# A change to a kernel

A Trainium2 kernel in Tile. Each change is traced through the code before it is run; then its result is given, and at the end why.

## The inputs

From the reference program:

~~~python
D_MODEL = 2048
BATCH = 1
SEQ = 1024
DEPTH = 1
CHUNK = 64
MIX_WIDTH = D_MODEL
ATT_WIDTH = MIX_WIDTH // 2
HG_WIDTH = MIX_WIDTH - ATT_WIDTH
ATT_HEAD_DIM = 128
ATT_HEADS = ATT_WIDTH // ATT_HEAD_DIM
ATT_LEFT_CHUNKS = 8
ATT_BAND = ATT_LEFT_CHUNKS + 1
MAX_REL = 128
HG_EXPAND = 128
HG_HEADS = HG_WIDTH // HG_EXPAND
HG_KDIM = HG_EXPAND
HG_FDIM = HG_HEADS * HG_KDIM
HG_VDIM = HG_WIDTH // HG_HEADS
IN_SPLITS = (ATT_WIDTH, ATT_WIDTH, ATT_WIDTH, ATT_WIDTH, HG_FDIM, HG_FDIM, HG_WIDTH, HG_WIDTH)
IN_COLS = sum(IN_SPLITS)
EPS = 1e-6
kernel_name = "hymba_chunkattn_hgrn2_adaln_block"
_drawn_inputs = setup_inputs
def setup_inputs(seed: int = 0) -> dict:
    key = jax.random.key(seed)
    ks = jax.random.split(key, 16)
    D = D_MODEL
    f32 = jnp.float32
    nrm = lambda k, s: jax.random.normal(k, s, f32)
    return {
        "x": nrm(ks[0], (BATCH, SEQ, D)),
        "c": nrm(ks[1], (BATCH, D)),
        "norm_g": 1.0 + 0.1 * nrm(ks[2], (DEPTH, D)),
        "w_ada": nrm(ks[3], (DEPTH, D, 3 * D)) * D ** -0.5,
        "b_ada": 0.01 * nrm(ks[4], (DEPTH, 3 * D)),
        "w_in": nrm(ks[5], (DEPTH, D, IN_COLS)) * D ** -0.5,
        "q_norm_g": 1.0 + 0.1 * nrm(ks[6], (DEPTH, ATT_HEAD_DIM)),
        "k_norm_g": 1.0 + 0.1 * nrm(ks[7], (DEPTH, ATT_HEAD_DIM)),
        "rel_bias": 0.5 * nrm(ks[8], (DEPTH, ATT_HEADS, 2 * MAX_REL + 1)),
        "lower_bounds": nrm(ks[9], (DEPTH + 1, HG_FDIM)),
        "hg_norm_g": 1.0 + 0.1 * nrm(ks[10], (DEPTH, HG_VDIM)),
        "w_out": nrm(ks[11], (DEPTH, MIX_WIDTH, D)) * MIX_WIDTH ** -0.5,
    }
def setup_inputs(seed=0):
    import zlib
    import numpy as np
    out = dict(_drawn_inputs(seed))
    spreads = {}
    factors = {'b_ada': 5.985, 'q_norm_g': 8.0, 'k_norm_g': 8.0, 'rel_bias': 3.522, 'lower_bounds': 2.916}
    for name, (base, spread) in spreads.items():
        noise = np.random.default_rng([zlib.crc32(name.encode()), seed]).standard_normal(out[name].shape)
        drawn = base * np.exp(spread * noise) if base else spread * noise
        out[name] = __import__('jax').numpy.asarray(drawn.astype(out[name].dtype))
    for name, factor in factors.items():
        out[name] = (out[name] * factor).astype(out[name].dtype)
    return out
~~~

## The kernel

This version passes the check below. Parts that the changes do not touch are left out, as marked.

~~~python
from contextlib import ExitStack
import concourse.bass as bass
import concourse.tile as tile
from concourse import mybir
from concourse._compat import with_exitstack
F32 = mybir.dt.float32
F32R = mybir.dt.float32r
BF16 = mybir.dt.bfloat16
I32 = mybir.dt.int32
U8 = mybir.dt.uint8
AF = mybir.ActivationFunctionType
OP = mybir.AluOpType
AX = mybir.AxisListType
PSUM = bass.MemoryType.PSUM
DRAM = bass.MemoryType.DRAM
T = 1024
D = 2048
NT = T // 128
NK = D // 128
HW = 1024
NH = 8
EPS = 1e-6
MARGIN = 0.15
def free_size(ap):
    n = 1
    for d in ap.shape[1:]:
        n *= d
    return n
def in_psum(ap):
    return getattr(ap, "space", None) == PSUM
def pe_cost(what, out, *ins, **kw):
    n = free_size(out)
    if what == "transpose" or ins[0].dtype == F32R:
        return max(0.108, n / 2400 + 0.002)
    return max(0.108, n / 600 + 0.005)
def dve_cost(what, out, *ins, **kw):
    n = max([free_size(out)] + [free_size(a) for a in ins[:1] if hasattr(a, "shape")])
    if what == "reciprocal":
        return 0.07 + n * 0.0063
    fast = what in ("tensor_copy", "tensor_scalar", "memset") and not any(
        in_psum(a) for a in (out,) + ins[:1] if hasattr(a, "shape"))
    return 0.085 + n * (0.00053 if fast else 0.00105)
def act_cost(what, out, *ins, **kw):
    n = 0.1 + free_size(out) * 0.00084
    return n + 0.1 * (hasattr(kw.get("scale"), "shape") + hasattr(kw.get("bias"), "shape") + ("accum_out" in kw))
def pool_cost(what, out, *ins, **kw):
    return 0.25 + free_size(out) * (0.166 if kw.get("op") == OP.pow else 0.0024)
class Stream:
    def __init__(self):
        self.t = 0.0
class Engine:
    cur = None
    def __init__(self, eng, main, cost):
        self.eng, self.main, self.cost, self.free = eng, main, cost, 0.0
    def __getattr__(self, op):
        f = getattr(self.eng, op)
        def issue(*a, **kw):
            st = Engine.cur or self.main
            start = max(self.free, st.t if st is not self.main else self.main.t)
            self.free = start + self.cost(op, *a, **kw)
            if st is not self.main:
                st.t = self.free + 0.13
            if self.cost is pe_cost:
                self.main.t = self.free
            return f(*a, **kw)
        return issue
NEG = -1.0e30
FMIN = 1.0e-9
NBIG = 14
POOLED = (2, 3, 6, 7)
GATEPACE = 5.0
OUTPACE = 20.0
FIRSTHALF = {4: ((0, 1), (1, 1)), 5: ((2, 1), (3, 1)), 6: ((4, 1),), 7: tuple((k, 0) for k in range(5, 10)),
             8: ((10, 0), (11, 0)), 9: ((12, 1), (13, 0), (14, 1), (15, 0))}
MODAT = {(2, 2): (1, 3, 5, 9, 12), (2, 1): (5, 9, 12), (1, 1): (1, 2, 4), (1, 2): (1, 2, 3, 4, 6)}
@with_exitstack
def tile_hymba(ctx, tc, x, c, norm_g, w_ada, b_ada, w_in, q_norm_g, k_norm_g, rel_bias,
# ... lines 78 to 89 left out
    const = ctx.enter_context(tc.tile_pool(name="const", bufs=1))
    hp = ctx.enter_context(tc.tile_pool(name="hp", bufs=32))
    wp = ctx.enter_context(tc.tile_pool(name="wp", bufs=3))
    big = ctx.enter_context(tc.tile_pool(name="big", bufs=NBIG))
    sm = ctx.enter_context(tc.tile_pool(name="sm", bufs=1))
    pj = ctx.enter_context(tc.tile_pool(name="pj", bufs=4, space=PSUM))
    mx_ctx = tc.tile_pool(name="mx", bufs=1, space=PSUM)
    mx = mx_ctx.__enter__()
    dr = ctx.enter_context(tc.tile_pool(name="dr", bufs=1, space=DRAM))
    ctx.enter_context(tc.manual_schedule())
    main = Stream()
    V, A = Engine(nc.vector, main, dve_cost), Engine(nc.scalar, main, act_cost)
    P, PE = Engine(nc.gpsimd, main, pool_cost), Engine(nc.tensor, main, pe_cost)
    DMA = nc.sync
    def T4(name, shape=(128, 1024), dt=F32):
        return big.tile(list(shape), dt, tag="t4", name=name)
    def MA(name, shape=(128, 1024)):
        return mx.tile(list(shape), F32, tag="ma", name=name)
    def MH(name, shape=(128, 1024)):
        return mx.tile(list(shape), F32, tag="mh", name=name)
    jp = const.tile([128, 128], I32, name="jp")
    P.iota(jp, pattern=[[1, 128]], base=0, channel_multiplier=-1)
    ident = const.tile([128, 128], F32, name="ident")
    V.tensor_scalar(ident, jp, 0.0, None, op0=OP.is_equal)
    ones = const.tile([128, 1], F32, name="ones")
    V.memset(ones, 1.0)
    onesr = const.tile([128, 1], F32R, name="onesr")
    A.activation(onesr, ones, AF.Copy)
    mhalf = const.tile([128, 16], F32, name="mhalf")
    V.memset(mhalf, -0.5)
    R_B, R_N, R_L, R_C, R_Q, R_K, R_H = 0, 48, 64, 80, 96, 97, 98
    cols = const.tile([128, 128], F32, name="cols")
    cact = const.tile([128, 16, 32], F32, name="cact")
    gcol = const.tile([128, 4], F32, name="gcol")
    rows = T4("rows", (128, 128))
    V.memset(rows, 0.0)
    rel = sm.tile([8, 257], F32, tag="PT", name="rel")
# ... lines 127 to 135 left out
    for half in range(2):
        for t in range(NT):
            xh.append(hp.tile([128, 1024], F32, tag="h", name=f"x{half}_{t}"))
# ... lines 139 to 142 left out
    def ada_steps(ks):
        nd = 8 // len(ks)
        return [range(d, d + nd) for d in range(0, NK, nd)]
    ada_list = [(ks, ds) for ks in groups for ds in ada_steps(ks)]
    ada_w = []
    def ada_load():
        if ada_list:
            ks, ds = ada_list.pop(0)
            ws = []
            for j in (0, D):
                w = T4("wada", (128, len(ds), len(ks) * 128))
                DMA.dma_start(w, wada_v[:, ds[0]:ds[-1] + 1, j + ks[0] * 128:j + ks[-1] * 128 + 128])
                ws.append(w)
            ada_w.append(ws)
    ada_acc = []
    def ada_part(ks, p, ds):
# ... lines 159 to 161 left out
        if ds[0] == 0:
            ada_acc.append(T4("adaacc", (128, 4, 256)))
        acc = ada_acc[-1]
        for i in (1, 0) if g == 0 else (1,):
            for n, d in enumerate(ds):
                dc = n % 4
                PE.matmul(p[32 * dc:32 * dc + 32, (1 - i) * c:(2 - i) * c], cact[:, d, :], ws[i][:, n, :],
                          start=(g == 0 and d < 4 and i == 1), stop=(d >= NK - 4),
                          tile_position=(0, 32 * dc), skip_group_check=True)
        for n, d in enumerate(ds if g else ()):
            w, cc = ws[0][:, n, :], cth[:, d:d + 1]
            if n in POOLED:
# ... lines 174 to 176 left out
                else:
                    A.activation(w, w, AF.Copy, scale=cc)
                    P.tensor_tensor(a, a, w, op=OP.add)
                continue
            a = acc[:, n % 2, 0:c]
            if d < 2:
                V.tensor_scalar(a, w, cc, None, op0=OP.mult)
            else:
                V.scalar_tensor_tensor(a, w, cc, a, op0=OP.mult, op1=OP.add)
        if ds[-1] == NK - 1:
            A.activation(acc[:, 2, 0:c], p[:, 0:c], AF.Copy)
# ... lines 188 to 193 left out
    def ada_cols(ks, p):
        acc = ada_acc.pop(0)
        n = len(ks)
        for i in range(2 * n):
            PE.matmul(p[:, i:i + 1], acc[:, 2 * (i // n), (i % n) * 128:(i % n + 1) * 128], ones,
                      start=(i == 0 and ks[0] == 0), stop=True, skip_group_check=True)
    shcol = const.tile([128, 16], F32, name="shcol")
    sccol = const.tile([128, 16], F32, name="sccol")
    hhi, hlo = [], []
    def make_h(ks, p):
# ... lines 204 to 207 left out
        if e < NK:
            V.memset(pm, 0.0)
        V.scalar_tensor_tensor(sc, sc, 1.0, cols[:, R_N + a:R_N + e], op0=OP.add, op1=OP.mult)
        for k in ks:
            hhi.append(hp.tile([128, 1024], F32R, tag="h", name=f"hh{k}"))
            hlo.append(hp.tile([128, 1024], F32R, tag="h", name=f"hl{k}"))
        for k in ks:
            a = T4("hf")
            V.tensor_scalar(a, xT[k], sccol[:, k:k + 1], shcol[:, k:k + 1], op0=OP.mult, op1=OP.add)
            for s in (slice(512, 1024), slice(0, 512)):
                A.activation(hhi[k][:, s], xT[k][:, s], AF.Identity, scale=sccol[:, k:k + 1], bias=shcol[:, k:k + 1])
                V.tensor_sub(hlo[k][:, s], a[:, s], hhi[k][:, s].bitcast(F32))
    xss = const.tile([128, NT, 2], F32, name="xss")
    xrs = const.tile([128, NT], F32, name="xrs")
    xT = [T4(f"xT{k}") if k >= 14 else hp.tile([128, 1024], F32, tag="h", name=f"xT{k}") for k in range(NK)]
    def x_squares(t):
        junk = T4("junk", (128, 2, 1024), BF16)
        A.activation(junk[:, 0], xh[t], AF.Square, accum_out=xss[:, t, 0:1])
        A.activation(junk[:, 1], xh[NT + t], AF.Square, accum_out=xss[:, t, 1:2])
    def x_rstd(t):
        r = xrs[:, t:t + 1]
        V.tensor_add(r, xss[:, t, 0:1], xss[:, t, 1:2])
        V.tensor_scalar(r, r, 1.0 / D, EPS, op0=OP.mult, op1=OP.add)
        P.tensor_tensor(r, r, mhalf[:, 0:1], op=OP.pow)
    def x_scale(t):
        for half in range(2):
            a = xh[half * NT + t]
            V.tensor_scalar(a, a, xrs[:, t:t + 1], None, op0=OP.mult)
    def x_transpose(th, k, eng):
        p = pj.tile([128, 512], F32, tag="pj", name="xTp")
        for t in range(4):
            PE.transpose(p[:, t * 128:(t + 1) * 128],
                         xh[(k // 8) * NT + 4 * th + t][:, (k % 8) * 128:(k % 8 + 1) * 128], ident)
        o = xT[k][:, th * 512:(th + 1) * 512]
        if eng is V:
            V.tensor_copy(o, p)
        else:
            A.activation(o, p, AF.Copy)
# ... lines 246 to 250 left out
    for t in range(NT):
# ... lines 252 to 255 left out
        if t == 6:
            cp = MH("cp")
            PE.transpose(cp[:, :128], rows, ident)
            V.tensor_copy(cols, cp[:, :128])
            V.tensor_scalar(gcol[:, 0:1], cols[:, R_Q:R_Q + 1], 128.0 ** -0.5, None, op0=OP.mult)
            V.tensor_copy(gcol[:, 1:2], cols[:, R_K:R_K + 1])
            V.tensor_scalar(gcol[:, 2:3], cols[:, R_H:R_H + 1], 0.5, None, op0=OP.mult)
            cth = const.tile([128, 16], F32, name="cth")
            A.activation(cth, cols[:, R_C:R_C + 16], AF.Tanh, scale=0.5)
            V.scalar_tensor_tensor(cth, cth, 1.0, cols[:, R_C:R_C + 16], op0=OP.add, op1=OP.mult)
            V.tensor_scalar(cth, cth, 0.5, None, op0=OP.mult)
            V.tensor_copy(cact[:, :, 0], cth)
        for k, eng in FIRSTHALF.get(t, ()):
# ... lines 269 to 276 left out
    def mod(g):
        ks = groups[g]
        p = pm if g else psC[:, 1, :]
        for ds in ada_steps(ks):
            ada_part(ks, p, ds)
            ada_load()
            yield
        ada_cols(ks, p)
        make_h(ks, p)
        yield
    gates = []
    class Weights:
        def __init__(self, specs):
            self.specs, self.raw, self.t, self.nd, self.ns = specs, {}, {}, 0, 0
        def dma(self, n):
            while self.nd < min(n + 1, len(self.specs)):
                src, ks, cs = self.specs[self.nd]
                raw = wp.tile([128, 2, 256], F32, tag="wraw", name="wraw", bufs=4)
                r = raw.rearrange("p a b -> p (a b)").rearrange("p (k c) -> p k c", k=len(ks))
                runs, i = [], 0
                while i < len(cs):
                    j = i + 1
                    while j < len(cs) and cs[j] - cs[j - 1] == cs[i + 1] - cs[i]:
                        j += 1
                    runs.append((i, j, cs[i], cs[i + 1] - cs[i] if j > i + 1 else 128))
                    i = j
                for i, j, c0, step in runs:
                    if step == 128 and ks[-1] == ks[0] + len(ks) - 1:
                        DMA.dma_start(r[:, :, i * 128:j * 128], src[:, ks[0]:ks[-1] + 1, c0:c0 + (j - i) * 128])
                        continue
# ... lines 307 to 316 left out
        def split(self, n):
            n = min(n, len(self.specs) - 1)
            self.dma(n)
            while self.ns <= n:
                raw = self.raw.pop(self.ns)
                hi = wp.tile([128, 2, 256], F32R, tag="whi", name="whi")
                lo = wp.tile([128, 2, 256], F32R, tag="wlo", name="wlo")
                A.activation(hi, raw, AF.Copy)
                V.tensor_sub(lo, raw, hi.bitcast(F32))
                self.t[self.ns] = (hi, lo)
                self.ns += 1
        def get(self, n):
            self.split(n)
            return self.t[n]
    def nat_unit(o, ahi, alo, t, w, i, k, first):
        hi, lo = w
        ts = slice(t * 128, (t + 1) * 128)
        last = k == NK - 1
        PE.matmul(o, ahi[:, ts], hi[:, i, :], start=(k == 0 and first), stop=False, skip_group_check=True)
        PE.matmul(o, ahi[:, ts], lo[:, i, :], start=False, stop=False, skip_group_check=True)
        PE.matmul(o, alo[:, ts], hi[:, i, :], start=False, stop=last, skip_group_check=True)
    def wide_unit(o, ahi, alo, t, w, k):
        hi, lo = (a.rearrange("p a b -> p (a b)") for a in w)
        ts = slice(t * 128, (t + 1) * 128)
        PE.matmul(o, ahi[:, ts], hi, start=(k == 0), stop=False)
        PE.matmul(o, ahi[:, ts], lo, start=False, stop=False)
        PE.matmul(o, alo[:, ts], hi, start=False, stop=(k == NK - 1))
    def tr_unit(o, k, h, w, i, cs):
        hi, lo = w
        ts = slice(h * 512, (h + 1) * 512)
        PE.matmul(o, hi[:, i, cs], hhi[k][:, ts], start=(k == 0), stop=False)
        PE.matmul(o, lo[:, i, cs], hhi[k][:, ts], start=False, stop=False)
        PE.matmul(o, hi[:, i, cs], hlo[k][:, ts], start=False, stop=(k == NK - 1))
    def rstd(ss, n, tag):
        r = sm.tile([128, n], F32, tag=tag, name=tag, bufs=2)
        V.tensor_scalar(r, ss, 1.0 / 128.0, EPS, op0=OP.mult, op1=OP.add)
        P.tensor_tensor(r, r, mhalf[:, :n], op=OP.pow)
        return r
    lb = const.tile([128, 8], F32, name="lb")
    la = const.tile([128, 8], F32, name="la")
    lh = const.tile([128, 16], F32, name="lh")
    l01 = const.tile([128, 16], F32, name="l01")
    lm = const.tile([128, 8], F32, name="lm")
    masks = const.tile([128, 3, 128], U8, name="masks")
    Amat = const.tile([128, 8, 128], F32, name="Amat")
    def tables():
# ... lines 363 to 370 left out
        V.tensor_mul(la, l01[:, 8:16], lm)
        V.tensor_scalar(la, la, 0.5, None, op0=OP.mult)
        V.tensor_add(lb, lb, la)
        V.tensor_scalar(lh[:, 0:8], la, -0.5, None, op0=OP.mult)
        V.tensor_scalar(lh[:, 8:16], la, 0.5, None, op0=OP.mult)
        tmp = T4("mtmp", (128, 4, 128))
        xt, xs, xf, up = tmp[:, 0, :].bitcast(I32), tmp[:, 1, :].bitcast(I32), tmp[:, 2, :], tmp[:, 3, :]
        P.iota(xt, pattern=[[1, 128]], base=0, channel_multiplier=0)
# ... lines 379 to 381 left out
        V.tensor_tensor(xs, xs, xt, op=OP.bitwise_xor)
        V.tensor_copy(xf, xs)
        V.tensor_scalar(up, jp, 0.0, None, op0=OP.is_ge)
        V.scalar_tensor_tensor(masks[:, 0, :], xf, 8.0, up, op0=OP.is_lt, op1=OP.mult)
        V.scalar_tensor_tensor(masks[:, 2, :], xf, 16.0, up, op0=OP.is_ge, op1=OP.mult)
        V.scalar_tensor_tensor(up, xf, 8.0, up, op0=OP.is_ge, op1=OP.mult)
        V.scalar_tensor_tensor(masks[:, 1, :], xf, 16.0, up, op0=OP.is_lt, op1=OP.mult)
        yield
        done.add("tables")
    done = set()
    active = []
    def spawn(gen):
        st = Stream()
        st.t = PE.free
        active.append((gen, st))
    def run_ready():
        again = True
        while again:
            again = False
            for e in list(active):
                gen, st = e
                if st.t + MARGIN > PE.free:
                    continue
                Engine.cur = st
                r = next(gen, "end")
                Engine.cur = main
                if r == "end":
                    active.remove(e)
                elif r is not None:
                    st.t = PE.free + 0.2
                    if r not in done:
                        continue
                again = True
    def need(flag):
        while flag not in done:
            yield flag
    def evac_vi(sa, sh, ps, t):
        A.activation(sa["v"][:, t, :], ps[:, 0:128], AF.Copy)
        A.activation(sh["v"][:, t, :], ps[:, 128:256], AF.Copy)
    def evac_all(sa, sh, ps, t):
        if "v" not in sa:
            sa["v"], sh["v"] = T4("v", (128, 8, 128)), T4("v", (128, 8, 128))
            sa["qk"] = [T4("qk", (128, 4, 256)) for _ in range(2)]
        V.tensor_copy(sa["qk"][t // 4][:, t % 4, :], ps[:, 0:256])
        if ps.shape[-1] == 512:
            evac_vi(sa, sh, ps[:, 256:512], t)
    def evac_z(st, ps, i):
        if i == 0:
            st["z"] = T4("z")
        z = st["z"][:, i * 512:(i + 1) * 512]
        A.activation(z, ps, AF.Tanh, scale=0.5)
        V.scalar_tensor_tensor(z, z, 1.0, ps, op0=OP.add, op1=OP.mult)
    def att_mix(h, st, direct):
        junk = sm.tile([128, 128], BF16, tag="junk", name="junk", bufs=2)
        qhi = qlo = khi = klo = nb = None
        def half(b):
            n = st["qk"][b]
            ss = sm.tile([128, 4, 2], F32, tag="qkss", name="qkss", bufs=2)
            for t in range(4):
                for j in range(2):
                    A.activation(junk, n[:, t, j * 128:(j + 1) * 128], AF.Square, accum_out=ss[:, t, j:j + 1])
                if t % 2:
                    yield
            r = rstd(ss.rearrange("p a b -> p (a b)"), 8, "qkr")
            yield
            if h and b == 0:
                yield from need(("att", h - 1))
            nonlocal qhi, qlo, khi, klo, nb
            if b == 0:
                nb = sm.tile([128, 256], F32, tag="nb", name="nb")
                DMA.dma_start(nb, bass.AP(tensor=rdr.tensor, offset=rdr.offset + h * 384, ap=[[1, 128], [1, 256]]))
            n = n.rearrange("p t (j c) -> p (t j) c", j=2)
            V.tensor_mul(n, n, r.unsqueeze(2).to_broadcast([128, 8, 128]))
            yield
            p = MA("qkT")
            for j in range(2):
                for t in range(4):
                    PE.transpose(p[:, (4 * j + t) * 128:(4 * j + t + 1) * 128], n[:, 2 * t + j, :], ident)
            if b == 0:
                qhi, qlo, khi, klo = (T4("qkT", dt=F32R) for _ in range(4))
            s = slice(512 * b, 512 * b + 512)
            for j, (hi, lo) in enumerate(((qhi, qlo), (khi, klo))):
                o = p[:, 512 * j:512 * j + 512]
                A.activation(hi[:, s], o, AF.Copy, scale=gcol[:, j:j + 1])
                V.scalar_tensor_tensor(lo[:, s], o, gcol[:, j:j + 1], hi[:, s].bitcast(F32),
                                       op0=OP.mult, op1=OP.subtract)
            st["qk"][b] = None
            yield
        yield from half(0)
        V.memset(nb[0:64, 0:64], NEG)
        for i in range(NT):
            if i == 4:
                yield from need(("qk", h))
                yield from half(1)
            j0 = max(0, i - 4)
            n = i - j0 + 1
            w = n * 128
            p = MA("att")
            qs = slice(i * 128, (i + 1) * 128)
            m = sm.tile([128, 4], F32, tag="mstat", name="mstat", bufs=3)
            Pt = sm.tile([128, 640], F32, tag="P", name="P")
            if w == 640:
                S = p.rearrange("p (a b) -> p a b", a=2)[:, :, 0:320]
                parts = [(0, 0, 320), (512, 320, 640)]
                near = p[:, 512 + 64:512 + 320]
                Pv = Pt.rearrange("p (a b) -> p a b", a=2)
            else:
                S = p[:, 0:w]
                parts = [(0, 0, w)]
                near = p[:, max(0, w - 256):w]
                Pv = Pt[:, 0:w]
            for o, a, e in parts:
                ks = slice(j0 * 128 + a, j0 * 128 + e)
                o = p[:, o:o + e - a]
                PE.matmul(o, qhi[:, qs], khi[:, ks], start=True, stop=False)
                PE.matmul(o, qhi[:, qs], klo[:, ks], start=False, stop=False)
                PE.matmul(o, qlo[:, qs], khi[:, ks], start=False, stop=True)
            if i >= 4:
                V.memset(p[64:128, 0:64], NEG)
            V.tensor_add(near, near, nb[:, 0:min(w, 256)][:, ::-1])
            V.tensor_reduce(m[:, 0:1], S, axis=AX.XY if w == 640 else AX.X, op=OP.max, negate=True)
            A.activation(Pv, S, AF.Exp, bias=m[:, 0:1], accum_out=m[:, 1:2])
            V.reciprocal(m[:, 2:3], m[:, 1:2])
            V.tensor_scalar(Pt[:, 0:w], Pt[:, 0:w], m[:, 2:3], None, op0=OP.mult)
            yield
            for j in range(n):
                PE.transpose(p[:, j * 128:(j + 1) * 128], Pt[:, j * 128:(j + 1) * 128], ident)
            PT = sm.tile([128, 640], F32, tag="PT", name="PT")
            A.activation(PT[:, 0:w], p[:, 0:w], AF.Copy)
            yield
            if i == 6:
                yield from need(("v", h))
            if i == 0:
                oT = T4("oT")
            o = p[:, 640:768]
            for j in range(n):
                PE.matmul(o, st["v"][:, j0 + j, :], PT[:, j * 128:(j + 1) * 128], start=(j == 0),
                          stop=(j == n - 1))
            A.activation(oT[:, qs], o, AF.Copy)
            yield
        done.add(("att", h))
        yield from need(("z", h))
        V.scalar_tensor_tensor(oT, oT, 0.5, st["z"], op0=OP.mult, op1=OP.mult)
        finish(h, oT, direct)
        yield
    O = {}
    OA = {}
    def half_tile(j):
        if j % 2 == 0:
            OA["half"] = hp.tile([128, 1024], F32, tag="h", name="oah")
        return OA["half"][:, (j % 2) * 512:(j % 2) * 512 + 512]
    def out_sums(j, a11, a12, a21, a22):
        y, z = (hp.tile([128, 1024], F32, tag="h", name=n) for n in ("oay", "oaz"))
        a7 = half_tile(j)
        V.tensor_add(y[:, 512:1024], a21, a22)
        V.tensor_add(y[:, 0:512], a11, a22)
        V.tensor_add(z[:, 0:512], a11, a12)
        V.tensor_sub(z[:, 512:1024], a21, a11)
        V.tensor_sub(a7, a12, a22)
        OA[j] = {1: y[:, 0:512], 2: y[:, 512:1024], 3: a11, 4: a22, 5: z[:, 0:512], 6: z[:, 512:1024], 7: a7}
    def finish(kt, oT, direct):
        if direct:
            O[kt] = oT
            if len(O) == 2:
                a, b = O[NH - 1], O[2 * NH - 1]
                out_sums(NH - 1, a[:, 0:512], b[:, 0:512], a[:, 512:1024], b[:, 512:1024])
        else:
            DMA.dma_start(odr[slot[kt]], oT)
    def hg_evac_qf(h, st):
        st["Q"], st["K"], st["F"] = T4("hgQ"), T4("hgK"), T4("hgF")
    def hg_bank_q(st, ps, i):
        q = st["Q"][:, i * 512:(i + 1) * 512]
        A.activation(q, ps, AF.Tanh, scale=0.5)
        V.scalar_tensor_tensor(q, q, 1.0, ps, op0=OP.add, op1=OP.mult)
    def hg_bank_f(st, ps, i):
        A.activation(st["F"][:, i * 512:(i + 1) * 512], ps, AF.Tanh, scale=0.5)
    def hg_mix(h, st, direct):
        yield from need("tables")
        Q, K, F = st["Q"], st["K"], st["F"]
        V.tensor_scalar(K, F, lh[:, h:h + 1], lh[:, 8 + h:9 + h], op0=OP.mult, op1=OP.add)
        yield
        V.tensor_scalar(F, F, la[:, h:h + 1], lb[:, h:h + 1], op0=OP.mult, op1=OP.add)
        yield
        V.tensor_scalar(F, F, FMIN, None, op0=OP.max)
        yield
        Dt, Rt = T4("hgD"), T4("hgR")
        ti = sm.tile([128, 256], F32, tag="hgT", name="hgT", bufs=2)
        d8, f8, q8, k8, r8 = (a.rearrange("p (n j) -> p n j", j=8) for a in (Dt, F, Q, K, Rt))
        V.tensor_copy(d8[:, :, 2:5:2], f8[:, :, 3:5])
        V.tensor_mul(d8[:, :, 1:6:4], d8[:, :, 2:5:2], f8[:, :, 2:6:3])
        yield
        V.tensor_mul(d8[:, :, 0:7:6], d8[:, :, 1:6:4], f8[:, :, 1:7:5])
        V.tensor_mul(d8[:, :, 7], d8[:, :, 6], f8[:, :, 7])
        p4 = ti[:, 0:128]
        V.tensor_mul(p4, d8[:, :, 0], f8[:, :, 0])
        yield
        for a, e in ((0, 3), (4, 8)):
            for n in (0, 64):
                V.reciprocal(r8[:, n:n + 64, a:e], d8[:, n:n + 64, a:e])
                yield
        V.tensor_mul(q8[:, :, 0:3], q8[:, :, 0:3], r8[:, :, 0:3])
        yield
        V.tensor_mul(q8[:, :, 4:8], q8[:, :, 4:8], d8[:, :, 4:8])
        yield
# ... lines 586 to 591 left out
        def take(j, p):
            for rows, ts in ([(slice(a, a + 32), slice(a, a + 32)) for a in range(0, 128, 32)] if j < 2 else
                             [(slice(0, 64), slice(0, 128)), (slice(64, 128), slice(64, 128))]):
                m = masks[rows, j, ts].unsqueeze(1)
                V.copy_predicated(Amat[rows, :, ts], m.to_broadcast([m.shape[0], 8, m.shape[-1]]), p[rows, :, ts])
        def level(p, w):
            for n in range(8):
                for a in range(0, 128, w):
                    s = slice(n * 128 + a, n * 128 + a + w)
                    PE.matmul(p[a:a + w, n, a:a + w], K[:, s], Q[:, s], start=True, stop=True,
                              skip_group_check=True, tile_position=(0, a))
# ... lines 603 to 653 left out
        KN = T4("hgKN", (128, 8, 128))
        A.activation(KN.rearrange("p a b -> p (a b)")[:, :896], pk[:, :896], AF.Copy)
        yield
        yield from need(("v", NH + h))
        v = st["v"]
        pu = MH("hgU", (128, 8, 128))
# ... lines 660 to 662 left out
        S = T4("hgS", (128, 8, 128))
        V.tensor_copy(S[:, 1, :], pu[:, 0, :])
        for n in range(1, 7):
            V.scalar_tensor_tensor(S[:, n + 1, :], S[:, n, :], dec[:, n:n + 1], pu[:, n, :],
                                   op0=OP.mult, op1=OP.add)
        yield
        po = MH("hgo", (128, 8, 128))
# ... lines 670 to 675 left out
        ss = sm.tile([128, 8], F32, tag="hgss", name="hgss", bufs=2)
        junk = sm.tile([128, 128], BF16, tag="junk", name="junk", bufs=2)
# ... lines 678 to 682 left out
        yield
        on = T4("hgon", (128, 8, 128))
        V.tensor_mul(on, po, r.unsqueeze(2).to_broadcast([128, 8, 128]))
        yield
        pt = MH("hgoT")
        for n in range(8):
            PE.transpose(pt[:, n * 128:(n + 1) * 128], on[:, n, :], ident)
        yield
        yield from need(("z", h))
        oT = T4("oT")
        V.scalar_tensor_tensor(oT, pt, gcol[:, 2:3], st["z"], op0=OP.mult, op1=OP.mult)
        finish(NH + h, oT, direct)
        done.add(("hg", h))
        yield
    def gate_gen():
        w2 = T4("wadag", (128, 2, 512))
        steps = [(g, j, d) for g in range(2) for j in range(2) for d in range(NK)]
        def load(n):
            g, j, d = steps[n]
            c0 = 2 * D + g * 1024 + j * 512
            DMA.dma_start(w2[:, n % 2, :], wada_v[:, d, c0:c0 + 512])
        load(0)
        load(1)
        for n, (g, j, d) in enumerate(steps):
            Engine.cur.t = max(Engine.cur.t, PE.free) + GATEPACE
            yield
            if j == d == 0:
                acc = T4("gacc")
            a, w, cc = acc[:, j * 512:(j + 1) * 512], w2[:, n % 2, :], cth[:, d:d + 1]
            if d == 0:
                V.tensor_scalar(a, w, cc, None, op0=OP.mult)
            else:
                V.scalar_tensor_tensor(a, w, cc, a, op0=OP.mult, op1=OP.add)
            if n + 2 < len(steps):
                load(n + 2)
            if j == 1 and d == 8:
                row = T4("brow", (1, 1024))
                DMA.dma_start(row, b_ada[:, 2 * D + g * 1024:2 * D + (g + 1) * 1024])
            if j == 1 and d == NK - 1:
                yield
                V.tensor_add(acc[0:1, :], acc[0:1, :], row)
                DMA.dma_start(gdr[g], acc)
        wait(10.0)
        yield
        yield from wout_gen()
    def wout_gen():
        for q in range(2):
            a, hi, lo = T4("gl"), T4("ghi", dt=F32R), T4("glo", dt=F32R)
            DMA.dma_start(a, gdr[q])
            A.activation(hi, a, AF.Copy)
            V.tensor_sub(lo, a, hi.bitcast(F32))
            yield
            p = MA("gb")
            for s in (slice(0, 512), slice(512, 1024)):
                PE.matmul(p[:, s], onesr.to_broadcast([128, 128]), hi[:, s], start=True, stop=False)
                PE.matmul(p[:, s], onesr.to_broadcast([128, 128]), lo[:, s], start=False, stop=True)
            gate = T4("gateb")
            A.activation(gate, p, AF.Copy)
            gate = gate.rearrange("p (a b) -> p a b", a=2)
            yield
            for j in range(NH):
                r1, r2 = T4("wor", (128, 2, 512)), T4("wor", (128, 2, 512))
                for r, e in ((r1, 2 * j), (r2, 2 * j + 1)):
                    DMA.dma_start(r.rearrange("p a b -> p (a b)"), wout_v[:, order[e], q * 1024:(q + 1) * 1024])
                wait(OUTPACE)
                yield
                V.tensor_mul(r1, r1, gate)
                yield
                V.tensor_mul(r2, r2, gate)
                yield
                b11, b12, b21, b22 = r1[:, 0, :], r1[:, 1, :], r2[:, 0, :], r2[:, 1, :]
                for ma, mb, fa, fb in ((1, 3, (V.tensor_add, b11, b22), (V.tensor_sub, b12, b22)),
                                       (4, 6, (V.tensor_sub, b21, b11), (V.tensor_add, b11, b12))):
                    o = T4("wos", (128, 2, 512))
                    fa[0](o[:, 0, :], *fa[1:])
                    yield
                    fb[0](o[:, 1, :], *fb[1:])
                    wait(2.0)
                    yield
                    DMA.dma_start(wdr[q, ma - 1, j], o[:, 0, :])
                    DMA.dma_start(wdr[q, mb - 1, j], o[:, 1, :])
                    if ma == 1:
                        DMA.dma_start(wdr[q, 1, j], b11)
                        DMA.dma_start(wdr[q, 4, j], b22)
                V.tensor_add(b21, b21, b22)
                wait(2.0)
                yield
                DMA.dma_start(wdr[q, 6, j], b21)
    def wait(us):
        Engine.cur.t = max(Engine.cur.t, PE.free) + us
    def b_(h, *blocks):
        return [i * HW + h * 128 for i in blocks]
    slices = []
    for h in range(NH):
        al = [("all", h, 0), ("all", h, 1)] if h else []
        slices += al + [("qf", h, 0), ("zz", h, 0)] if h < NH - 1 else [("qf", h, 0)] + al + [("zz", h, 0)]
    order = []
    for h in range(NH):
        order += [h, NH + h]
    slot = {kt: i for i, kt in enumerate(order)}
    specs, first = [], {}
# ... lines 784 to 794 left out
    W = Weights(specs)
    st_att = [dict() for _ in range(NH)]
    st_hg = [dict() for _ in range(NH)]
    st = st_att[0]
    W.dma(1)
    W.dma(3)
    m = mod(0)
    for k in range(NK):
        if k in (2, 4, 8, 12, 13)[:4]:
            next(m)
        if k == (2, 4, 8, 12, 13)[4]:
            W.split(0)
            next(m)
        x_transpose(1, k, A if k % 2 else V)
    bank = [pj.tile([128, 512], F32, tag="pj", name="pjn") for _ in range(4)]
    bank += [psB[:, 0, :], psB[:, 1, :], psC[:, 0, :], psC[:, 1, 0:256]]
    rrev = sm.tile([8, 384], F32, tag="P", name="rrev")
    V.memset(rrev, 0.0)
    V.tensor_scalar(rrev[:, 0:256], rel[:, 1:257], rel[:, 256:257], None, op0=OP.subtract)
    rdr = dr.tile([8, 384], F32, name="rdr")
    DMA.dma_start(rdr, rrev)
    gdr = dr.tile([2, 128, 1024], F32, name="gdr")
    odr = dr.tile([14, 128, 1024], F32, name="odr")
    wdr = dr.tile([2, 7, NH, 128, 512], F32, name="wdr")
    for g, ks in enumerate(groups):
        m = mod(g + 1) if g + 1 < len(groups) else None
        at = MODAT[len(ks), len(groups[g + 1])] if m else ()
        units = [(k, t) for k in ks for t in ((7, 4, 5, 6, 0, 1, 2, 3) if m else (7, 6, 5, 4, 0, 1, 2, 3))]
        for u, (k, t) in enumerate(units):
            if u in at:
                next(m)
            w = W.get(k)
            if t < 7:
                wide_unit(bank[t], hhi[k], hlo[k], t, w, k)
            else:
                nat_unit(bank[7], hhi[k], hlo[k], 7, w, 0, k, True)
            if t == 5 and k < NK - 1:
                W.split(k + 1)
                W.dma(k + 4)
            if t == 1 and k == NK - 2:
                W.split(k + 2)
                W.dma(k + 5)
            if k == NK - 1:
                for t_ in {6: (7, 6), 4: (5, 4)}.get(t, (t,) if t < 4 else ()):
                    evac_all(st, st_hg[0], bank[t_], t_)
    done.add(("qk", 0))
    spawn(att_mix(0, st, False))
    spawn(tables())
    def ahead(n, u):
        if u == 0:
            W.dma(n + 4)
            W.split(n + 2)
    def reload_o(j):
        oa, ob = (odr[slot[order[i]]] for i in (2 * j, 2 * j + 1))
        x_ = hp.tile([128, 1024], F32, tag="h", name="oax")
        r = T4("orl")
        DMA.dma_start(x_[:, 0:512], oa[:, 0:512])
        DMA.dma_start(x_[:, 512:1024], ob[:, 512:1024])
        DMA.dma_start(r[:, 0:512], ob[:, 0:512])
        DMA.dma_start(r[:, 512:1024], oa[:, 512:1024])
        out_sums(j, x_[:, 0:512], r[:, 0:512], r[:, 512:1024], x_[:, 512:1024])
    CHAIN = ((2, 0, True), (3, 1, True), (4, 0, False), (5, 1, False), (1, 0, True), (6, 1, True), (7, 0, False))
    steps = [(q, m, j) for q in range(2) for m, _, _ in CHAIN for j in range(NH)]
    raws, wsp, asp = {}, {}, {}
    def right_dma(n):
        for i in range(len(raws), min(n + 1, len(steps))):
            q, m, j = steps[i]
            raws[i] = wp.tile([128, 512], F32, tag="wraw", name="wraw", bufs=4)
            DMA.dma_start(raws[i], wdr[q, m - 1, j])
    def right_split(n):
        right_dma(n)
        for i in range(len(wsp), min(n + 1, len(steps))):
            hi = wp.tile([128, 512], F32R, tag="whi", name="whi")
            lo = wp.tile([128, 512], F32R, tag="wlo", name="wlo")
            A.activation(hi, raws[i], AF.Copy)
            V.tensor_sub(lo, raws[i], hi.bitcast(F32))
            wsp[i] = (hi, lo)
    def left_split(n):
        for i in range(len(asp), min(n + 1, len(steps))):
            _, m, j = steps[i]
            while j not in OA:
                PE.free += 0.5
                run_ready()
            hl = T4("ahl", (128, 2, 512), F32R)
            A.activation(hl[:, 0, :], OA[j][m], AF.Copy)
            V.tensor_sub(hl[:, 1, :], OA[j][m], hl[:, 0, :].bitcast(F32))
            asp[i] = hl
    later, stores = None, []
    def res(name):
        t = [hp.tile([128, 2, 512], F32, tag="h", name=name) if i < 1 else T4(name, (128, 2, 512)) for i in range(2)]
        return [t[u // 2][:, u % 2, :] for u in range(4)]
    for sl in slices:
        kind, h, half = sl
        sa, sh = st_att[h], st_hg[h]
        ps = [pj.tile([128, 512], F32, tag="pj", name="pj") for _ in range(4)]
        if kind == "all":
            for k in range(NK):
                n = first[sl] + k
                w = W.get(n)
                for u in range(4):
# ... lines 895 to 899 left out
            if half == 0:
                spawn(att_mix(h, sa, h == NH - 1))
            else:
                done.update((("qk", h), ("v", h), ("v", NH + h)))
        else:
            if sl == slices[0]:
                rest = MH("rest", (128, 256))
            for kk in range(8):
# ... lines 908 to 924 left out
                if sl == slices[0]:
# ... lines 926 to 930 left out
                    if last:
                        evac_vi(sa, sh, rest, 7)
                        done.update((("v", 0), ("v", NH)))
                if sl == slices[-1] and kk >= 1:
                    reload_o(kk - 1)
                if sl == slices[-1] and kk >= 6:
                    right_dma(2 * kk - 10)
                    right_split(kk - 6)
# ... lines 939 to 941 left out
            if kind == "qf":
                spawn(hg_mix(h, sh, h == NH - 1))
            else:
                done.add(("z", h))
        run_ready()
    xs = {}
    def load_x(i, q, r, c, u):
        t, c0 = 4 * (r - 1) + u, q * 1024 + (c - 1) * 512
        xs[i] = T4("xs", (128, 512))
        DMA.dma_start(xs[i], x_v[:, t, c0:c0 + 512])
    def store(q, r, c, u, y):
        t, c0 = 4 * (r - 1) + u, q * 1024 + (c - 1) * 512
        DMA.dma_start(out_v[:, t, c0:c0 + 512], y)
    def finals(q, C):
        todo = [("22", u) for u in range(4)] + [(k_, u) for u in range(4) for k_ in ("v+", "v-", "21", "12", "11")]
        need_x = [e for e in todo if e[0] in BLOCK]
        late = []
        for i in range(2):
            load_x(i, q, *BLOCK[need_x[i][0]], need_x[i][1])
        nx = 0
        for k_, u in todo:
            yield
            v = C["v"][u]
            if k_ == "v+":
                V.tensor_add(v, v, C["21"][u])
            elif k_ == "v-":
                V.tensor_sub(v, v, C["12"][u])
            else:
                if nx + 2 < len(need_x):
                    load_x(nx + 2, q, *BLOCK[need_x[nx + 2][0]], need_x[nx + 2][1])
                y = v if k_ == "11" else C[k_][u]
                V.tensor_add(y, y, xs.pop(nx))
                nx += 1
                if k_ in ("21", "12"):
                    late.append((q, *BLOCK[k_], u, y))
            if len(late) > 1:
                store(*late.pop(0))
        yield
        for a in late:
            yield
            store(*a)
        yield
    BLOCK = {"11": (1, 1), "12": (1, 2), "21": (2, 1), "22": (2, 2)}
    banks = [[pj.tile([128, 512], F32, tag="pj", name="pjo") for _ in range(4)], None]
    n = 0
    for q in range(2):
        C = {}
        for m, s_, fresh in CHAIN:
            if s_ == 1 and banks[1] is None:
                mx_ctx.__exit__(None, None, None)
                po_ = ctx.enter_context(tc.tile_pool(name="po", bufs=4, space=PSUM))
                banks[1] = [po_.tile([128, 512], F32, tag="po", name="po") for _ in range(4)]
            for j in range(NH):
                for u in range(4):
                    if u == 0:
                        right_dma(n + 4)
                        right_split(n + 2)
                    if u == 2:
                        left_split(n + 2)
                    right_split(n)
                    left_split(n)
                    (whi, wlo), hl = wsp[n], asp[n]
                    b = banks[s_][u]
                    ts = slice(u * 128, (u + 1) * 128)
                    first, last = fresh and j == 0, j == NH - 1
                    PE.matmul(b, hl[:, 0, ts], whi, start=first, stop=False, skip_group_check=True)
                    PE.matmul(b, hl[:, 0, ts], wlo, start=False, stop=False, skip_group_check=True)
                    PE.matmul(b, hl[:, 1, ts], whi, start=False, stop=last, skip_group_check=True)
                    run_ready()
                    if last:
                        if m == 2:
                            if u == 0:
                                C["v"] = res("cv")
                            A.activation(C["v"][u], b, AF.Copy, scale=-1.0)
                        elif m == 3:
                            V.tensor_add(C["v"][u], C["v"][u], b)
                        elif m in (4, 5):
                            k_ = {4: "21", 5: "12"}[m]
                            if u == 0:
                                C[k_] = res("c" + k_)
                            A.activation(C[k_][u], b, AF.Copy)
                        elif m == 1:
                            if u == 0:
                                C["22"] = res("c22")
                            v, c21, c12 = C["v"][u], C["21"][u], C["12"][u]
                            V.tensor_add(C["22"][u], v, b)
                            if u == 3:
                                later = finals(q, C)
                        elif m == 6:
                            y = C["22"][u]
                            V.tensor_add(y, y, b)
                            stores.append((q, 2, 2, u, y))
                        else:
                            y = C["v"][u]
                            V.tensor_add(y, y, b)
                            stores.append((q, 1, 1, u, y))
                            if q == 1:
                                store(*stores.pop(0))
                    elif m in (6, 7) and u in (1, 3):
                        next(later, None)
                        if stores and u == 3:
                            store(*stores.pop(0))
                    elif stores and u == 3:
                        store(*stores.pop(0))
                n += 1
    assert not stores
_INS = ["x", "c", "norm_g", "w_ada", "b_ada", "w_in", "q_norm_g", "k_norm_g", "rel_bias",
        "lower_bounds", "hg_norm_g", "w_out"]
_OUTS = [((1, 1024, 2048), "float32")]
def kernel(**inputs):
    import numpy as _np
    import concourse.bacc as _bacc
    import concourse.tile as _tile
    from concourse import mybir as _mybir
# ... lines 1056 to 1058 left out
    for name in _INS:
        a = _np.ascontiguousarray(inputs[name])
        arrays[f"in_{name}_dram"] = a
        args.append(nc.dram_tensor(f"in_{name}_dram", a.shape, _mybir.dt.from_np(a.dtype), kind="ExternalInput").ap())
    for i, (shape, dtype) in enumerate(_OUTS):
        dt = _mybir.dt.from_np(_np.dtype(dtype))
        args.append(nc.dram_tensor(f"out_{i}_dram", shape, dt, kind="ExternalOutput").ap())
# ... lines 1066 to 1070 left out
~~~

## The check

Each version is built for the chip and then run in the instruction-level simulator with its race detector on. The run must end, and the outputs must be finite and agree with the reference within bounds. A version can fail by a data race, a semaphore race, a deadlock, NaN or inf, wrong values, a read of memory that it has not written, or a refusal by the build. The simulator fills memory that was never written with NaN and refuses most reads of bytes that still belong to an earlier tile. Tile gives a tile its slot at its first write; tiles of one tag take their slots in the order in which the code first writes them, while other ready work may be reordered; a deadlock over slots is found when the kernel is built.

## Change 1, to the kernel above

~~~diff
--- before.py
+++ after.py
@@ -477,6 +477,7 @@
             n = i - j0 + 1
             w = n * 128
             p = MA("att")
+            done.add("ma")
             qs = slice(i * 128, (i + 1) * 128)
             m = sm.tile([128, 4], F32, tag="mstat", name="mstat", bufs=3)
             Pt = sm.tile([128, 640], F32, tag="P", name="P")
@@ -518,6 +519,7 @@
                 PE.matmul(o, st["v"][:, j0 + j, :], PT[:, j * 128:(j + 1) * 128], start=(j == 0),
                           stop=(j == n - 1))
             A.activation(oT[:, qs], o, AF.Copy)
+            done.discard("ma")
             yield
         done.add(("att", h))
         yield from need(("z", h))
@@ -531,14 +533,16 @@
             OA["half"] = hp.tile([128, 1024], F32, tag="h", name="oah")
         return OA["half"][:, (j % 2) * 512:(j % 2) * 512 + 512]
     def out_sums(j, a11, a12, a21, a22):
-        y, z = (hp.tile([128, 1024], F32, tag="h", name=n) for n in ("oay", "oaz"))
+        y = hp.tile([128, 1024], F32, tag="h", name="oay")
         a7 = half_tile(j)
         V.tensor_add(y[:, 512:1024], a21, a22)
-        V.tensor_add(y[:, 0:512], a11, a22)
-        V.tensor_add(z[:, 0:512], a11, a12)
-        V.tensor_sub(z[:, 512:1024], a21, a11)
-        V.tensor_sub(a7, a12, a22)
-        OA[j] = {1: y[:, 0:512], 2: y[:, 512:1024], 3: a11, 4: a22, 5: z[:, 0:512], 6: z[:, 512:1024], 7: a7}
+        OA[j] = {1: y[:, 0:512], 2: y[:, 512:1024], 3: a11, 4: a22, 5: a12, 6: a21, 7: a7}
+    def more_sums(j):
+        o = OA[j]
+        for f, m, a, b in ((V.tensor_add, 1, 3, 4), (V.tensor_sub, 7, 5, 4), (V.tensor_add, 5, 3, 5),
+                           (V.tensor_sub, 6, 6, 3)):
+            f(o[m], o[a], o[b])
+            yield
     def finish(kt, oT, direct):
         if direct:
             O[kt] = oT
@@ -729,9 +733,15 @@
         for q in range(2):
             a, hi, lo = T4("gl"), T4("ghi", dt=F32R), T4("glo", dt=F32R)
             DMA.dma_start(a, gdr[q])
+            wait(8.0)
+            yield
             A.activation(hi, a, AF.Copy)
             V.tensor_sub(lo, a, hi.bitcast(F32))
-            yield
+            wait(5.0)
+            yield
+            while "ma" in done:
+                wait(0.3)
+                yield
             p = MA("gb")
             for s in (slice(0, 512), slice(512, 1024)):
                 PE.matmul(p[:, s], onesr.to_broadcast([128, 128]), hi[:, s], start=True, stop=False)
@@ -846,8 +856,7 @@
             W.split(n + 2)
     def reload_o(j):
         oa, ob = (odr[slot[order[i]]] for i in (2 * j, 2 * j + 1))
-        x_ = hp.tile([128, 1024], F32, tag="h", name="oax")
-        r = T4("orl")
+        x_, r = (hp.tile([128, 1024], F32, tag="h", name=n) for n in ("oax", "oar"))
         DMA.dma_start(x_[:, 0:512], oa[:, 0:512])
         DMA.dma_start(x_[:, 512:1024], ob[:, 512:1024])
         DMA.dma_start(r[:, 0:512], ob[:, 0:512])
@@ -984,6 +993,7 @@
     BLOCK = {"11": (1, 1), "12": (1, 2), "21": (2, 1), "22": (2, 2)}
     banks = [[pj.tile([128, 512], F32, tag="pj", name="pjo") for _ in range(4)], None]
     n = 0
+    sums = (None for j in range(NH) for _ in more_sums(j))
     for q in range(2):
         C = {}
         for m, s_, fresh in CHAIN:
@@ -1008,6 +1018,8 @@
                     PE.matmul(b, hl[:, 0, ts], wlo, start=False, stop=False, skip_group_check=True)
                     PE.matmul(b, hl[:, 1, ts], whi, start=False, stop=last, skip_group_check=True)
                     run_ready()
+                    if q == 0 and m in (3, 4) and u % 2:
+                        next(sums, None)
                     if last:
                         if m == 2:
                             if u == 0:
~~~

### Trace

1. The hunks in order:
   - Two `att_mix` hunks add and discard the Python flag "ma" around the life of the PSUM tile `p = MA("att")`.
   - `out_sums` drops the tile `oaz` (tag "h") and four of its five operations; `more_sums` does those four later, two of them in place.
   - `wout_gen` gains `wait(8.0)`, `wait(5.0)`, a yield and a poll on "ma" before `MA("gb")`.
   - `reload_o` moves `r` from tag "t4" to tag "h".
   - The final part adds the generator `sums`.
   - It is advanced when `q == 0 and m in (3, 4) and u % 2`.

2. The flag. `done.add("ma")` follows `p = MA("att")`, before its first matmul, with no yield between. `done.discard("ma")` follows `A.activation(oT[:, qs], o, AF.Copy)`, the last access to `p`. Tag "ma" has one slot (`mx`, bufs=1). If `gb` were first written while an `att` tile still had transposes to issue, its matmul would wait on the in-order PE stream for a release that needs later PE work. The poll `while "ma" in done` closes that case. After it, `MA("gb")`, four matmuls and `A.activation(gate, p, AF.Copy)` run with no yield, so no `att` tile can start between them.

3. Can two heads disturb one flag, one discarding it while the other holds a tile? Head h reaches its first loop trip only after `half(0)`, which contains `yield from need(("att", h - 1))`, and that flag is added after the previous head's last discard. The heads exclude each other. The `qkT` tile in `half` is allocated, transposed into and read out with no yield, at i=4 or before i=0, when "ma" is clear. It needs no flag.

4. Can the poll spin for ever? Each trip calls `wait(0.3)`, which puts `Engine.cur.t` above `PE.free`, and yields None. `run_ready` then meets `st.t + MARGIN > PE.free` and skips it until main issues more PE work. The flag is held across `need(("v", h))` at i=6, but for h >= 1 "v" is marked together with "qk", which i=4 already required. For h=0 it is marked in the first slice. Every head clears the flag eight times and leaves it clear after its end, so a missed gap costs delay only.

5. Does the delay make a reader overtake `wdr`, or put `gb` after `mx_ctx.__exit__`? The added time is about 13 us per q plus polling. A 512-column F32R matmul is modelled at 0.215 us, so an "all" slice of 16·4·3 matmuls is about 41 us, and a head with four such slices about 165 us; eight heads exceed 1100 us. `gate_gen` takes 64·5 = 320 us and `wout_gen` roughly 16·28 = 450 us. Two delays of 13 us plus some polling fit in the remaining few hundred microseconds. The place where `gate_gen` is spawned is not printed, so this is an estimate, not a proof.

6. T4 slots. The new yields let `ghi` and `glo` live through the poll, and `gl` alone through the first wait. That is at most three tiles. The later loop of the same generator holds `gate`, `r1`, `r2` and one or two `wos`, four or five tiles, over far longer stretches. So the generator's own peak does not rise. What it coincides with can shift by those microseconds; hg_mix is partly left out, so the total of 14 cannot be formed. `reload_o` now takes one fewer T4 tile.

7. Tag "h" in the last slice. Old `reload_o` used x_, y, z and, for even j, a half tile. The new one uses x_, oar and y; `half_tile` still calls `hp.tile`, but its first write moves to `more_sums`. Each kk retires two k values, hence four hhi/hlo tiles. For j=0 at kk=1, three are needed against four retired by kk=0; for j=6 at kk=7, 21 against 28. Demand is no higher than before.

8. Tag "h" at the end. y is 8, x_ 7, oar 7, oah 4: 26. One tile each from `cv`, `c21`, `c12`, `c22` gives 30 of 32. Does the late first write of oah reverse an order? In q=0, `cv` is written at the end of m=2, then oah for j=0 and 2 during m=3, j=4 and 6 during m=4. All fit without a reuse among them. In q=1 the third result tile can take one from q=0, whose stores were issued during m=6, m=7 and the start of q=1.

9. The arithmetic of `more_sums`. OA[j] starts as 3=a11, 4=a22, 5=a12, 6=a21, with y's upper half already a21+a22.
   - First: 1 = a11+a22.
   - Second: 7 = a12−a22, before 5 changes.
   - Third: 5 = a11+a12 in place.
   - Fourth: 6 = a21−a11 in place.

   These are the old five values. Entries 3 and 4 are never overwritten. a12 and a21 are the halves of `oar`, or of the direct `oT` tiles for j=7, distinct from a11 and a22.

10. Are the four done before their readers? `q == 0 and m in (3, 4) and u % 2` gives 2·8·2 = 32 calls, and 8·4 = 32 operations are needed. j=0..3 finish in m=3, j=4..7 in m=4; the 32nd is at j=7, u=3. The earliest reader looks ahead: `left_split(n + 2)` at u=2 of m=4, j=6 reads OA[0][5], operation 3, done in m=3. At j=7, u=2 it reads OA[1][5], operation 7, also done. From m=5, j=0 on, all 32 are issued. m=2, 3 and 4 read only y's upper half, a11 and a22.

11. Can `more_sums(7)` meet a missing OA[7]? `left_split` loops on `while j not in OA` for every j during m=2, so all eight exist before the first call. In q=1 the gate on q is false and the finished values are reused, not summed twice.

12. Lifetimes for j=7. The direct tiles a and b now serve m=5 and m=6 of q=1 instead of ending at m=3 and m=4. T4 then holds four result tiles, up to two direct tiles, about three `ahl` and up to three `xs`: about 12 of 14. New operations are FP32 SBUF adds on VectorE starting at partition 0. The Trainium skill on VectorE warns that its drain does not order a same-engine read after write; here the in-place updates and later reads are on tracked tiles, so Tile adds the waits.

13. Weighing: the riskiest new access is the in-place write of OA[j][5] and [6], closed by the 32-call count and by operation 7 preceding 5. The remaining risk is the shifted schedule around T4 slots and the unseen spawn point, where a slot cycle would show as a deadlock at build. No printed line leads to one, so a pass is expected.

Verdict before the run: it passes the check (chance of passing: 83 in 100).

### Result

The version passed the check.

## Why change 1 passed

A near version deadlocked:

~~~text
DeadlockException: Deadlock detected!
Tile gb_9080 (needed by I-9081, InstMatmult from kernel.py::65) is waiting for a slot of tag 'ma' of pool 'mx' (bufs=1); all of that tag's slots are held by att_9040.
If the tiles on a line above must be live at the same time, raise bufs= for their tag or give some of them another tag.
  line 1073, in kernel: with _tile.TileContext(nc) as tc:
~~~

From that version to this one:

~~~diff
--- before.py
+++ after.py
@@ -478,4 +478,5 @@
             w = n * 128
             p = MA("att")
+            done.add("ma")
             qs = slice(i * 128, (i + 1) * 128)
             m = sm.tile([128, 4], F32, tag="mstat", name="mstat", bufs=3)
@@ -519,4 +520,5 @@
                           stop=(j == n - 1))
             A.activation(oT[:, qs], o, AF.Copy)
+            done.discard("ma")
             yield
         done.add(("att", h))
@@ -738,4 +740,7 @@
             wait(5.0)
             yield
+            while "ma" in done:
+                wait(0.3)
+                yield
             p = MA("gb")
             for s in (slice(0, 512), slice(512, 1024)):
~~~

The easiest place to break is the one-slot tag "ma". An `att` tile is held across two yields in every trip of `att_mix`: after the scores, and after the copy to `PT` (a third at i=6 if "v" is missing). Its last reader, `A.activation(oT[:, qs], o, AF.Copy)`, needs matmuls that come later in the PE stream. If `wout_gen` runs `p = MA("gb")` in such a pause, the `gb` matmul waits for the slot ahead of the PE work that would free it.

The near version has the `wait(8.0)` and `wait(5.0)` pauses but no flag. Its message says exactly this: `gb_9080`, needed by a matmul, waits for tag "ma", held by `att_9040`. The three hunks add `done.add("ma")`, `done.discard("ma")` and `while "ma" in done:`. From the poll to `A.activation(gate, p, AF.Copy)` there is no yield, so `gb` takes and uses the slot only when no `att` tile is open.

The kernel before the change had no such guard. Likely only the moment at which its single yield resumed kept `gb` outside an open `att` tile, and the new pauses moved that moment (where it resumed is not run).

The rule comes from the message and the code: one slot, and PE work kept in its written order by `tc.manual_schedule()`.

On a chip. No chip run of this version is shown, and a pass in the simulator leaves that open.

The trace in hindsight. The forecast was right. Step 2 decided it: it names the wait of `gb` behind an open `att` tile that the near version hit, and the poll that closes it. Steps 3 and 4 rightly exclude a second holder and an endless poll. One clause of step 4 is too narrow: the poll is not skipped only "until main issues more PE work", since `PE.free` also rises with the matmuls of other generators and with `PE.free += 0.5` in `left_split`; its conclusion stands. Recounts agree: 32 calls for 32 operations, 26 then 30 of 32 "h" tiles. Step 13 ranks the in-place writes as riskiest; the near run points to the slot of step 2 instead. Step 5 rested on a time estimate with the spawn of `gate_gen` unseen, step 6 on hg_mix partly left out, and step 7 took two retired k values per kk from unprinted lines. The pass settles those doubts for this build's schedule: no slot cycle, and no late `wdr` value that changed the output.

To carry over. When a change moves the moment at which one generator takes a single-slot PSUM tag, check whether another generator holds that tag across a yield with PE work still to issue, and whether a guard covers the whole span from first write to last read.
